# A change to a kernel

A Trainium2 kernel in Tile for eight cores. Each change is traced through the code before it is run; then its result is given, and at the end why.

## The inputs

From the reference program:

~~~python
D_MODEL = 1024
BATCH = 1
SEQ = 2048
DEPTH = 1
GDN_HEAD_DIM = 128
GDN_WIDTH = D_MODEL // 2
GDN_HEADS = GDN_WIDTH // GDN_HEAD_DIM
GDN_CONV = 4
CHUNK = 64
SC_WIDTH = D_MODEL - GDN_WIDTH
SC_GROUPS = 8
SC_CONV = 3
MIX_WIDTH = GDN_WIDTH + SC_WIDTH
IN_COLS = 4 * GDN_WIDTH + 2 * GDN_HEADS + 3 * SC_WIDTH
N_MEM = 256
XATTN_HEADS = 4
XATTN_HEAD_DIM = D_MODEL // XATTN_HEADS
D_FF = ((8 * D_MODEL + 3 * 256 - 1) // (3 * 256)) * 256
EPS = 1e-6
kernel_name = "hybrid_gdn_shortconv_memxattn_block"
_drawn_inputs = setup_float32
def setup_float32(seed: int = 0) -> dict:
    key = jax.random.key(0)
    ks = jax.random.split(key, 24)
    f32 = jnp.float32
    L = DEPTH
    def dense(k, fan_in, shape):
        return jax.random.normal(k, shape, f32) * (fan_in ** -0.5)
    def gain(k, n):
        return 1.0 + 0.02 * jax.random.normal(k, (L, n), f32)
    dt = jnp.exp(jax.random.uniform(ks[5], (L, GDN_HEADS), f32, np.log(1e-3), np.log(1e-1)))
    return {
        "x": jax.random.normal(ks[0], (BATCH, SEQ, D_MODEL), f32),
        "mem": jax.random.normal(ks[1], (BATCH, N_MEM, D_MODEL), f32),
        "norm_mix_g": gain(ks[2], D_MODEL),
        "w_in": dense(ks[3], D_MODEL, (L, D_MODEL, IN_COLS)),
        "conv_qkv_w": dense(ks[4], GDN_CONV, (L, GDN_CONV, 3 * GDN_WIDTH)),
        "a_log": jnp.log(jax.random.uniform(ks[6], (L, GDN_HEADS), f32, 1.0, 16.0)),
        "dt_bias": dt + jnp.log(-jnp.expm1(-dt)),
        "gdn_norm_g": gain(ks[7], GDN_HEAD_DIM),
        "conv_sc_w": dense(ks[8], SC_CONV, (L, SC_CONV, SC_WIDTH)),
        "sc_norm_g": gain(ks[9], SC_WIDTH),
        "w_out": dense(ks[10], MIX_WIDTH, (L, MIX_WIDTH, D_MODEL)),
        "norm_x_g": gain(ks[11], D_MODEL),
        "norm_mem_g": gain(ks[12], D_MODEL),
        "w_xq": dense(ks[13], D_MODEL, (L, D_MODEL, D_MODEL)),
        "w_xk": dense(ks[14], D_MODEL, (L, D_MODEL, D_MODEL)),
        "w_xv": dense(ks[15], D_MODEL, (L, D_MODEL, D_MODEL)),
        "w_xo": dense(ks[16], D_MODEL, (L, D_MODEL, D_MODEL)),
        "norm_ffn_g": gain(ks[17], D_MODEL),
        "w_gate": dense(ks[18], D_MODEL, (L, D_MODEL, D_FF)),
        "w_up": dense(ks[19], D_MODEL, (L, D_MODEL, D_FF)),
        "w_down": dense(ks[20], D_FF, (L, D_FF, D_MODEL)),
        "norm_final_g": 1.0 + 0.02 * jax.random.normal(ks[21], (D_MODEL,), f32),
    }
def setup_float32(seed=0):
    import zlib
    import numpy as np
    out = dict(_drawn_inputs(seed))
    spreads = {}
    factors = {'gdn_norm_g': 7.845,
     'sc_norm_g': 4.825,
     'norm_x_g': 8.0,
     'norm_mem_g': 8.0,
     'norm_ffn_g': 4.748,
     'norm_final_g': 2.747}
    for name, (base, spread) in spreads.items():
        noise = np.random.default_rng([zlib.crc32(name.encode()), seed]).standard_normal(out[name].shape)
        drawn = base * np.exp(spread * noise) if base else spread * noise
        out[name] = __import__('jax').numpy.asarray(drawn.astype(out[name].dtype))
    for name, factor in factors.items():
        out[name] = (out[name] * factor).astype(out[name].dtype)
    return out
def setup_inputs():
    return {k: jnp.asarray(v).astype(jnp.bfloat16) for k, v in setup_float32(0).items()}
~~~

## The kernel

This version passes the check below. Parts that the changes do not touch are left out, as marked.

~~~python
import numpy as np
import ml_dtypes
import concourse.bass as bass
import concourse.tile as tile
from concourse import mybir
from concourse.libnrt import PhysicalAddress, get_dma_mask_from_physical, logical_to_physical_core_id
BF = mybir.dt.bfloat16
F32 = mybir.dt.float32
HF = mybir.dt.float16
AF = mybir.ActivationFunctionType
OP = mybir.AluOpType
AX = mybir.AxisListType
GROUPS = [list(range(8))]
EPS = 1e-6
LEVELS = (2, 4, 8, 16, 32, 64)
def input_shard_spec():
    ab = ("core_a", "core_b")
    return {
        "mem": (None, "hbm", None),
        "w_xq": (None, None, ab),
        "w_xk": (None, None, ab),
        "w_xv": (None, None, ab),
        "w_xo": (None, ab, None),
    }
def _constants():
# ... lines 26 to 28 left out
    c["htab"] = np.tile(np.array([[0.0] + [1.0] * 7]), (128, 1))
# ... lines 30 to 33 left out
    def blk(bs):
        b = i // bs
        return (b[:, None] // 2 == b[None, :] // 2) & (b[:, None] % 2 == 1) & (b[None, :] % 2 == 0)
# ... lines 37 to 48 left out
def kernel(tc, ins, outs):
    nc = tc.nc
    PE, ACT, DVE, POOL, SP = nc.tensor, nc.scalar, nc.vector, nc.gpsimd, nc.sync
    out = outs[0]
    pid = nc.partition_id()
    SIG_SET, LOG_SET, SILU_SET = "sigmoid_and_others", "natural_log_exp_and_others", "silu_and_others"
    TABLED = (AF.Exp, AF.Ln, AF.Sigmoid, AF.Silu)
    phase = {"load": None, "uses": []}
    def order(later, earlier):
        tc.add_manual_dep(later.ins, earlier.ins.name,
                          mybir.DependencyInfo(mybir.DependencyClass.NoSync, mybir.DependencyReason.DATA),
                          reason="table order")
    def act_phase(name):
        load = ACT.preload_act_table_set(name)
        for u in phase["uses"]:
            order(load, u)
        if phase["load"] is not None:
            order(load, phase["load"])
        phase["load"], phase["uses"] = load, []
    def act(o, i, f, **kw):
        r = ACT.activation(out=o, in_=i, func=f, **kw)
        if f in TABLED:
            order(r, phase["load"])
            phase["uses"].append(r)
        return r
    def mm(o, l, r, start, stop):
        return PE.matmul(o, l, r, start=start, stop=stop, skip_group_check=True)
    def tt(o, a, b, op, eng=None):
        return (eng or DVE).tensor_tensor(out=o, in0=a, in1=b, op=op)
    def stt(o, a, s, b, op0, op1, **kw):
        return DVE.scalar_tensor_tensor(out=o, in0=a, scalar=s, in1=b, op0=op0, op1=op1, **kw)
    def ts(o, a, s1, op0, s2=None, op1=None, eng=None):
        kw = {} if op1 is None else {"op1": op1}
        return (eng or DVE).tensor_scalar(out=o, in0=a, scalar1=s1, scalar2=s2, op0=op0, **kw)
    from contextlib import ExitStack
    with ExitStack() as es:
        es.enter_context(tc.manual_schedule(engines={mybir.EngineType.PE}))
        P = es.enter_context(tc.sbuf_pool(name="persist", bufs=1))
        WIN = es.enter_context(tc.sbuf_pool(name="win", bufs=6))
        PS = es.enter_context(tc.psum_pool(name="ps", bufs=1))
        def pst(name="mm", bufs=4, shape=(128, 512), dt=F32):
            return PS.tile(list(shape), dt, name=name, tag=name, bufs=bufs)
        early_pool = tc.sbuf_pool(name="early", bufs=1)
        E_ = early_pool.__enter__()
        scratch = P.tile([128, 16384], HF, name="scratch", tag="AB", bufs=1)
        def carve(o, n):
            return scratch[:, o:o + n]
        x = ins["x"]
        xt = P.tile([128, 2, 1024], BF, name="xt")
        xh = E_.tile([3, 1024], BF, name="xh", tag="blk", bufs=2)[:]
# ... lines 99 to 106 left out
        ctile = P.tile([128, call.shape[1]], BF, name="ctile")
# ... lines 108 to 113 left out
        rowsa = E_.tile([56, 128], BF, name="rowsa")
        rowsb = E_.tile([41, 128], BF, name="rowsb")
        pos = {}
        def row_load(tile_, base, r0, nm, n, eng):
            src = ins[nm]
            flat = src[0, :] if len(src.shape) == 2 else src[0, :, :].flatten()
            eng.dma_start(out=tile_[r0:r0 + n, :], in_=flat.rearrange("(r p) -> r p", p=128))
            pos[nm] = base + r0
# ... lines 122 to 125 left out
        def load_win(c0, eng=SP):
            t = WIN.tile([128, 8, 512], BF, name="win")
            for k2 in range(2):
                eng.dma_start(out=t[:, 4 * k2:4 * k2 + 4, :], in_=winv[:, 4 * k2:4 * k2 + 4, c0:c0 + 512])
            return t
        wab = E_.tile([128, 8, 8], BF, name="wab")
        SP.dma_start(out=wab[:], in_=winv[:, :, 2048:2056])
        SP.dma_start(out=ctile[:, 136:], in_=cdram[:, 136:])
        wk, wq, wv = [load_win(c0) for c0 in (512, 0, 1024)]
        memt = E_.tile([128, 1024], BF, name="memt")
        SP.dma_start(out=memt[:], in_=ins["mem"][0, :, :])
        wqk = WIN.tile([128, 8, 512], BF, name="win")
        wvo = WIN.tile([128, 8, 512], BF, name="win")
        for nm, dst, c0 in (("w_xk", wqk, 256), ("w_xq", wqk, 0), ("w_xv", wvo, 0)):
            SP.dma_start(out=dst[:, :, c0:c0 + 256], in_=ins[nm][0, :, :].rearrange("(k p) n -> p k n", p=128))
        wo = E_.tile([128, 2, 1024], BF, name="wo")
        SP.dma_start(out=wo[:], in_=ins["w_xo"][0, :, :].rearrange("(k p) n -> p k n", p=128))
        wz, wc, wh, wb = [load_win(c0) for c0 in (1536, 2568, 3080, 2056)]
        adt = E_.tile([128, 8], BF, name="adt")
        POOL.dma_start(out=adt[:, 0:4], in_=ins["a_log"][0:1, :].to_broadcast([128, 4]))
        POOL.dma_start(out=adt[:, 4:8], in_=ins["dt_bias"][0:1, :].to_broadcast([128, 4]))
# ... lines 147 to 153 left out
        ones = P.tile([128, 128], BF, name="ones")
        DVE.memset(ones[:], 1.0)
        idh = P.tile([128, 128], HF, name="idh")
        DVE.tensor_copy(idh[:], identb)
        ident = idh[:]
        nident = P.tile([128, 128], HF, name="nident")
        triu = E_.tile([128, 128], F32, name="triu")
        onesf = E_.tile([128, 128], F32, name="onesf")
        POOL.memset(onesf[:], 1.0)
        ts(nident[:], ident, -1.0, OP.mult, eng=POOL)
        YN = []
# ... lines 165 to 172 left out
        mhalf = P.tile([128, 1], F32, name="mhalf")
        DVE.memset(mhalf[:], -0.5)
        epst = P.tile([128, 1], F32, name="epst")
        DVE.memset(epst[:], EPS)
        eps = epst[:, 0:1]
        onet = P.tile([128, 1], F32, name="onet")
# ... lines 179 to 183 left out
        vecs = P.tile([128, 97], F32, name="vecs")
        def vec(nm, j):
            return vecs[:, pos[nm] + j:pos[nm] + j + 1]
        junk = P.tile([128, 1024], BF, name="junk")
        junk2 = carve(13312, 1024)
        def sum_squares(src, n, name, parts=128, eng=None):
            ss = P.tile([parts, 1], F32, name="ss_" + name)
            if eng is DVE:
                stt(junk2[0:parts, 0:n], src, 1.0, src, OP.mult, OP.mult, accum_out=ss[:])
            else:
                act(junk[0:parts, 0:n], src, AF.Square, accum_out=ss[:])
            return ss
        def rstd_of(ss, n, name, parts=128):
            v = P.tile([parts, 1], F32, name="v_" + name)
            ts(v[:], ss, 1.0 / n, OP.mult, EPS, OP.add, eng=POOL)
            r = P.tile([parts, 1], F32, name="r_" + name)
            tt(r[:], v[:], mhalf[0:parts, :], OP.pow, POOL)
            return r
        def rstd_log(ss, n, name):
            l = P.tile([128, 1], F32, name="l_" + name)
            act(l[:], ss, AF.Ln, scale=1.0 / n, bias=eps)
            r = P.tile([128, 1], F32, name="r_" + name)
            act(r[:], l[:], AF.Exp, scale=-0.5)
            return r
        kdg = carve(14336, 2048).rearrange("p (m t) -> p m t", m=16)
        xnT = E_.tile([128, 8, 260], HF, name="xnT")
# ... lines 210 to 216 left out
        ss3 = E_.tile([128, 3], F32, name="ss3")
        DVE.memset(ss3[:], 1.0)
        hmask = E_.tile([128, 1], F32, name="hmask")
# ... lines 220 to 227 left out
        l3 = E_.tile([128, 3], F32, name="l3")
        act(l3[:], ss3[:], AF.Ln, scale=1.0 / 1024, bias=eps)
        r3 = E_.tile([128, 3], F32, name="r3")
        act(r3[:], l3[:], AF.Exp, scale=-0.5)
        dg = []
        for t in range(2):
            d = P.tile([128, 128], HF, name="dg%d" % t)
            ts(d[:], ident, r3[:, t:t + 1], OP.mult)
            dg.append(d)
        dgh = E_.tile([3, 3], HF, name="dgh")
# ... lines 238 to 248 left out
        sm = lambda n, w, dt=F32: P.tile([128, w], dt, name=n)
# ... lines 250 to 253 left out
        ab = E_.tile([128, 2, 8], F32, name="ab")
# ... lines 255 to 257 left out
        nabs = E_.tile([128, 2, 8], F32, name="nabs")
        stt(nabs[:], ab[:], -1.0, ab[:], OP.mult, OP.min)
        e1 = E_.tile([128, 2, 8], F32, name="e1")
        act(e1[:], nabs[:], AF.Exp)
        l1 = E_.tile([128, 2, 8], F32, name="l1")
# ... lines 263 to 267 left out
        sp_ = E_.tile([128, 2, 4], F32, name="sp_")
        stt(sp_[:], ab[:, :, 0:4], 0.0, l1[:, :, 0:4], OP.max, OP.add)
        lnb = E_.tile([128, 2, 4], F32, name="lnb")
        stt(lnb[:], ab[:, :, 4:8], 0.0, l1[:, :, 4:8], OP.min, OP.subtract)
        gneg = E_.tile([128, 2, 4], F32, name="gneg")
# ... lines 273 to 275 left out
        qk = E_.tile([128, 4, 2, 2, 128], HF, name="qk")
        vT = E_.tile([128, 4, 2, 128], HF, name="vT")
        def project(win, m, dst, c0=0, n=259):
            ps = pst("mm", 4)
            for k in range(8):
                mm(ps[:, 0:n], win[:, k, m * 128:(m + 1) * 128], xnT[:, k, c0:c0 + n], k == 0, k == 7)
            if dst is not None:
                act(dst, ps[:, 0:n], AF.Copy)
            return ps
        def conv_start(win, m, wbase):
            src = E_.tile([128, 260], F32, name="prt", bufs=4)
            ps = project(win, m, src[:, 0:259])
            acc = E_.tile([128, 256], F32, name="acc", bufs=8)
            act(acc[:], ps[:, 0:256], AF.Copy, scale=vec("conv_qkv_w", wbase + m))
            return src, acc, wbase + m
        def conv_taps(st, taps=(1, 2, 3)):
            src, acc, j = st
            for tap in taps:
                stt(acc[:], src[:, tap:tap + 256], vec("conv_qkv_w", tap * 12 + j), acc[:], OP.mult, OP.add)
        def conv_finish(st, dst, sqs=None):
            acc = st[1]
            sg = E_.tile([128, 256], F32, name="sgm", bufs=3)
            act(sg[:], acc[:], AF.Sigmoid)
            a3 = acc[:].rearrange("p (c t) -> p c t", c=2)
            s3 = sg[:].rearrange("p (c t) -> p c t", c=2)
            tt(dst, s3, a3, OP.mult, POOL)
            if sqs is not None:
                sq = E_.tile([128, 2, 128], BF, name="sq", bufs=4)
                tt(sq[:], dst, dst, OP.mult, POOL)
                sqs.append(sq)
        def square_sums(sqs):
            pss = pst("gd", 4)
            for m, sq in enumerate(sqs):
                for c in range(2):
                    mm(pss[:, c * 4 + m:c * 4 + m + 1], sq[:, c, :], ones[:, 0:1], True, True)
            return pss
        def split_rows(src, n, name):
            rsp = E_.tile([128, 2, n], HF, name="rsp" + name)
            ts(rsp[:, 0, :], src, 0.25, OP.mult)
            stt(rsp[:, 1, :], src, 0.25, rsp[:, 0, :], OP.mult, OP.subtract)
            return rsp
        def rows_of(rsp, n, name):
            p = pst("gd", 4, (128, 512), HF)
            PE.transpose(p[0:2 * n, 0:128], rsp[:].rearrange("p a b -> p (a b)"), ident)
            return p
        def rows_copy(p, n, name):
            RT = E_.tile([2 * n, 128], HF, name="RT" + name)
            DVE.tensor_copy(RT[:], p[0:2 * n, 0:128])
            return RT
        sqk, kprt = [], []
        def k_project(m):
            kprt.append(E_.tile([128, 260], HF, name="kprt", bufs=2))
            project(wk, m, kprt[m][:, 0:259])
        def k_conv(m):
            pc = pst("mm", 4)
            for tap in range(4):
                mm(pc[:, 0:256], kdg[:, 4 * m + tap, :], kprt[m][:, tap:tap + 256], tap == 0, tap == 3)
            sg = E_.tile([128, 256], F32, name="sgm", bufs=3)
            act(sg[:], pc[:, 0:256], AF.Sigmoid)
            dst = qk[:, m, :, 0, :]
            tt(dst, pc[:, 0:256].rearrange("p (c t) -> p c t", c=2), sg[:].rearrange("p (c t) -> p c t", c=2), OP.mult)
            sq = E_.tile([128, 2, 128], BF, name="sq", bufs=4)
            tt(sq[:], dst, dst, OP.mult)
            sqk.append(sq)
        k_project(0)
        k_project(1)
# ... lines 342 to 344 left out
        mm(plam[:, 8:16], onesf[:], gv, True, True)
        lam = sm("lam", 16)
        DVE.tensor_copy(lam[:], plam[:, 0:16])
        lamc, laml = lam[:, 0:8], lam[:, 8:16]
        lb8 = sm("lb8", 8)
        tt(lb8[:], lamc, lnbv, OP.add)
        k_project(2)
        k_conv(1)
# ... lines 353 to 360 left out
        b4 = lambda a: a.unsqueeze(1).to_broadcast([128, 4, 128])
        r4 = lambda a: a.rearrange("p (h j) -> p h j", h=4)
        def fill(n):
            for _ in range(n):
                if fillers:
                    fillers.popleft()()
        sqq = []
        def q_piece(m):
            st = conv_start(wq, m, 0)
            conv_taps(st)
            conv_finish(st, qk[:, m, :, 1, :], sqq)
        def v_piece(m):
            st = conv_start(wv, m, 8)
            conv_taps(st)
            conv_finish(st, vT[:, m])
        zg = E_.tile([128, 4, 256], HF, name="zg")
        def z_piece(m):
            zc = E_.tile([128, 260], F32, name="prt", bufs=4)
            project(wz, m, zc[:, 0:256], 3, 256)
            th = E_.tile([128, 256], F32, name="sgm", bufs=3)
            act(th[:], zc[:, 0:256], AF.Sigmoid)
            tt(zg[:, m, :], zc[:, 0:256], th[:], OP.mult, POOL)
        mixT = P.tile([128, 8, 256], HF, name="mixT")
        sc = {}
        def c_piece(m):
            sc["c"] = E_.tile([128, 260], F32, name="prt", bufs=4)
            project(wc, m, sc["c"][:, 0:259])
        def h_piece(m):
            ps = project(wh, m, None)
            ch = E_.tile([128, 260], F32, name="ch", bufs=2)
            tt(ch[:, 0:259], ps[:, 0:259], sc["c"][:, 0:259], OP.mult)
            acc = E_.tile([128, 256], F32, name="sacc", tag="acc", bufs=8)
            act(acc[:], ch[:, 1:257], AF.Copy, scale=vec("conv_sc_w", m))
            for tap in range(1, 3):
                stt(acc[:], ch[:, 1 + tap:257 + tap], vec("conv_sc_w", tap * 4 + m), acc[:], OP.mult, OP.add)
            sc[m] = acc
        def b_piece(m):
            ps2 = project(wb, m, None, 3, 256)
            y = E_.tile([128, 256], HF, name="y", bufs=4)
            tt(y[:], ps2[:, 0:256], sc[m][:], OP.mult)
            ysq = E_.tile([128, 256], BF, name="ysq", bufs=4)
            act(ysq[:], y[:], AF.Square)
            sc["y", m] = (y, ysq)
        def y_norm(m):
            y, ysq = sc["y", m]
            pn = pst("gd", 4)
            mm(pn[:, 0:256], C["g64"], ysq[:], True, True)
            yl = E_.tile([128, 256], F32, name="yl", tag="acc", bufs=8)
            act(yl[:], pn[:, 0:256], AF.Ln, scale=1.0 / 64, bias=eps)
            yr = E_.tile([128, 256], HF, name="yr", bufs=2)
            act(yr[:], yl[:], AF.Exp, scale=-0.5)
            stt(mixT[:, 4 + m, :], y[:], vec("sc_norm_g", m), yr[:], OP.mult, OP.mult)
        from functools import partial
        memT = E_.tile([128, 8, 128], HF, name="memT")
        KT = E_.tile([128, 2, 128], HF, name="KT")
        VT = E_.tile([128, 2, 128], HF, name="VT")
        WqT = E_.tile([128, 2, 8, 128], BF, name="WqT")
        absend = E_.tile([128, 2048], HF, name="absend")
        g16 = sm("g16", 8)
        def mem_transpose():
            ts(g16[:], vecs[:, pos["norm_x_g"]:pos["norm_x_g"] + 8], 1.0 / 16, OP.mult)
            for k4 in range(2):
                pt = pst("mm", 4)
                for k in range(4):
                    kk = 4 * k4 + k
                    mm(pt[:, k * 128:(k + 1) * 128], memt[:, kk * 128:(kk + 1) * 128], dgm[:], True, True)
                j = pos["norm_mem_g"] + 4 * k4
                tt(memT[:, 4 * k4:4 * k4 + 4, :], r4(pt[:]), bc4(vecs[:, j:j + 4]), OP.mult)
        def mem_kv(dst, src, c0):
            ps = pst("mm", 4)
            for d in range(2):
                for k in range(8):
                    mm(ps[:, d * 128:(d + 1) * 128], src[:, k, c0 + d * 128:c0 + (d + 1) * 128], memT[:, k, :], k == 0, k == 7)
            act(dst[:], ps[:, 0:256].rearrange("p (d m) -> p d m", d=2), AF.Copy)
        def mem_wq():
            for d in range(2):
                for k4 in range(2):
                    pt = pst("mm", 4, (128, 512), BF)
                    for k in range(4):
                        PE.transpose(pt[:, k * 128:(k + 1) * 128], wqk[:, 4 * k4 + k, d * 128:(d + 1) * 128], identb)
                    act(WqT[:, d, 4 * k4:4 * k4 + 4, :], r4(pt[:]), AF.Copy)
        def mem_a():
            for k4 in range(2):
                ps = pst("mm", 4)
                for k in range(4):
                    for d in range(2):
                        mm(ps[:, k * 128:(k + 1) * 128], WqT[:, d, 4 * k4 + k, :], KT[:, d, :], d == 0, d == 1)
                tt(absend[:, k4 * 512:(k4 + 1) * 512].rearrange("p (k m) -> p k m", k=4), r4(ps[:]),
                   bc4(g16[:, 4 * k4:4 * k4 + 4]), OP.mult)
        def mem_b():
            for n in range(2):
                ps = pst("mm", 4)
                for d in range(2):
                    mm(ps[:], VT[:, d, :], wo[:, d, n * 512:(n + 1) * 512], d == 0, d == 1)
                act(absend[:, 1024 + n * 512:1024 + (n + 1) * 512], ps[:], AF.Copy)
        mem_pieces = [mem_transpose, mem_wq, partial(mem_kv, KT, wqk, 256), partial(mem_kv, VT, wvo, 0), mem_a, mem_b]
        seq = [mem_pieces[0], partial(v_piece, 1), mem_pieces[1], partial(v_piece, 2), mem_pieces[2],
               partial(v_piece, 3), mem_pieces[3]]
        seq += [mem_pieces[4], partial(z_piece, 0), mem_pieces[5]] + [partial(z_piece, m) for m in range(1, 4)]
        for m in range(4):
            seq += [partial(c_piece, m), partial(h_piece, m)]
        fillers.extend(seq + [partial(b_piece, m) for m in range(4)])
        q0 = conv_start(wq, 0, 0)
        k_conv(3)
        act_phase(LOG_SET)
        q1 = conv_start(wq, 1, 0)
        pss = square_sums(sqk)
        lssk = sm("lssk", 8)
        act(lssk[:], pss[:, 0:8], AF.Ln, bias=eps)
        conv_taps(q0, (1, 2))
        R = E_.tile([128, 16], F32, name="R")
        lr = sm("lr", 8)
        ts(lr[:], lssk[:], -0.5, OP.mult)
        tt(R[:, 8:16], lr[:], lamc, OP.subtract)
        tt(R[:, 0:8], lr[:], lb8[:], OP.add)
        rsp = split_rows(R[:], 16, "k")
        es4 = E_.tile([128, 4, 8], F32, name="es4")
        POOL.tensor_copy(es4[:, 0, :], R[:, 0:8])
        tt(es4[:, 1, :], R[:, 8:16], laml, OP.add, POOL)
        POOL.tensor_copy(es4[:, 2, :], lnbv)
        POOL.tensor_copy(es4[:, 3, :], laml)
        q2 = conv_start(wq, 2, 0)
        prow = rows_of(rsp, 16, "k")
        conv_taps(q0, (3,))
        RT = rows_copy(prow, 16, "k")
        sel = lambda n, k: selt[n][0:k, :].unsqueeze(2).to_broadcast([k, 4, 128])
        selcol = lambda n, k, h: selt[n][0:k, h:h + 1].to_broadcast([k, 128])
        A, T, U, Es = [], [], [], []
        pks = []
        for c in range(2):
            pk = pst("gd", 4)
            for h in range(4):
                mm(pk[:, h * 128:(h + 1) * 128], qk[:, h, c, 0, :], qk[:, h, c, 0, :], True, True)
            pks.append(pk)
        for c in range(2):
            pe_ = pst("gd", 4)
            mm(r4(pe_[:]), identb, b4(C["nega"]), True, False)
            mm(r4(pe_[:]), RT[:], sel("sa%d" % c, 32), False, False)
            for h in range(4):
                mm(pe_[:, h * 128:(h + 1) * 128], selcol("sk%d" % c, 32, h), RT[:], False, h == 3)
            E = E_.tile([128, 4, 128], HF, name="E", bufs=2)
            act(E[:], r4(pe_[:]), AF.Exp)
            Es.append(E)
        sc4 = E_.tile([128, 4, 8], F32, name="sc4")
        act(sc4[:], es4[:], AF.Exp)
        conv_taps(q1)
        for c in range(2):
            a_ = carve(8192 + 512 * c, 512).rearrange("p (h j) -> p h j", h=4)
            t_ = carve(9216 + 512 * c, 512).rearrange("p (h j) -> p h j", h=4)
            u_ = carve(10240 + 512 * c, 512).rearrange("p (h j) -> p h j", h=4)
            tt(a_[:], r4(pks[c][:]), Es[c][:], OP.mult)
            tt(t_[:], a_[:], b4(C["m1"]), OP.mult)
            tt(t_[:], t_[:], b4(ident), OP.add)
            A.append(a_); T.append(t_); U.append(u_)
        q3 = conv_start(wq, 3, 0)
        v0 = conv_start(wv, 0, 8)
        pus = []
        for c in range(2):
            pu = pst("gd", 4, (128, 512), HF)
            for h in range(4):
                PE.transpose(pu[:, h * 128:(h + 1) * 128], T[c][:, h, :], ident)
            pus.append(pu)
        act(U[0][:], r4(pus[0][:]), AF.Copy)
        act(U[1][:], r4(pus[1][:]), AF.Copy)
        conv_taps(q2)
        act_phase(SIG_SET)
        conv_finish(q0, qk[:, 0, :, 1, :], sqq)
        conv_finish(q1, qk[:, 1, :, 1, :], sqq)
        ssm = sum_squares(memt[:], 1024, "mem")
        rmem = rstd_of(ssm[:], 1024, "mem")
        dgm = E_.tile([128, 128], HF, name="dgm")
        ts(dgm[:], ident, rmem[:, 0:1], OP.mult)
        region.close()
        conv_finish(q2, qk[:, 2, :, 1, :], sqq)
        conv_taps(q3)
        conv_finish(q3, qk[:, 3, :, 1, :], sqq)
        conv_taps(v0)
        conv_finish(v0, vT[:, 0])
        def token_side(c, j, src, slot, dst):
            p = pst("gd", 4, (128, 512), HF)
            for h in range(4):
                PE.transpose(p[:, h * 128:(h + 1) * 128], src(h), ident)
            for s_, d in zip(j, dst):
                tt(d, r4(p[:]), bc4(s_), OP.mult)
        rhs = [carve(6144 + 1024 * c, 1024).rearrange("p (h j) -> p h j", h=4) for c in range(2)]
        KD = [carve(11264 + 512 * c, 512).rearrange("p (h j) -> p h j", h=4) for c in range(2)]
        QD = [E_.tile([128, 4, 128], HF, name="qd%d" % c) for c in range(2)]
        WU = [E_.tile([128, 4, 256], HF, name="wu%d" % c) for c in range(2)]
        for bs in LEVELS:
            nb = 64 // bs
            v = lambda ap: ap.rearrange("p (n s b) -> p n s b", s=2, b=bs)
            v4 = lambda ap: ap.rearrange("p h (n s b) -> p h n s b", s=2, b=bs)
            with tc.high_priority():
                for c in range(2):
                    py = pst("gd", 4)
                    for h in range(4):
                        mm(py[:, h * 64:(h + 1) * 64], A[c][:, h, :], v(U[c][:, h, :])[:, :, 1, :], True, True)
                    yn = YN[c][bs]
                    tt(v4(yn)[:, :, :, 1, :], py[:, 0:256].rearrange("p (h n b) -> p h n b", h=4, b=bs),
                       C["my%d" % bs].rearrange("p (n b) -> p n b", b=bs).unsqueeze(1).to_broadcast([128, 4, nb, bs]),
                       OP.mult)
            fill(1)
            with tc.high_priority():
                for c in range(2):
                    yn = YN[c][bs]
                    pu = pst("gd", 4)
                    for h in range(4):
                        mm(pu[:, h * 64:(h + 1) * 64], T[c][:, h, :], v(yn[:, h, :])[:, :, 1, :], True, True)
                    if bs < 64:
                        for h in range(4):
                            o = pu[:, 256 + h * 64:256 + (h + 1) * 64]
                            tf = v(T[c][:, h, :])[:, :, 0, :]
                            mm(o, yn[:, h, :], tf, True, False)
                            mm(o, ident, tf, False, True)
                    us = v4(U[c][:])[:, :, :, 1, :]
                    tt(us, pu[:, 0:256].rearrange("p (h n b) -> p h n b", h=4, b=bs), us, OP.add)
                    if bs < 64:
                        act(v4(T[c][:])[:, :, :, 0, :], pu[:, 256:512].rearrange("p (h n b) -> p h n b", h=4, b=bs),
                            AF.Copy)
            fill(1)
            if bs == 16:
                for c in range(2):
                    token_side(c, (sc4[:, 0, 4 * c:4 * c + 4], sc4[:, 1, 4 * c:4 * c + 4]),
                               lambda h: qk[:, h, c, 0, :], None, (rhs[c][:, :, 0:128], KD[c][:]))
        fill(1)
        act_phase(LOG_SET)
        hp = tc.high_priority()
        hp.__enter__()
        pssq = square_sums(sqq)
        lssq = sm("lssq", 8)
        act(lssq[:], pssq[:, 0:8], AF.Ln, bias=eps)
        lrq = sm("lrq", 8)
        ts(lrq[:], lssq[:], -0.5, OP.mult, float(-0.5 * np.log(128.0)), OP.add)
        rho = sm("rho", 8)
        tt(rho[:], lrq[:], lamc, OP.add)
        erho = sm("erho", 8)
        act(erho[:], rho[:], AF.Exp)
        rspq = split_rows(rho[:], 8, "q")
        hp.__exit__(None, None, None)
# ... lines 600 to 603 left out
        hp.__exit__(None, None, None)
        fill(1)
        hp = tc.high_priority()
        hp.__enter__()
        for c in range(2):
            for hh in range(2):
                pw = pst("gd", 4)
                for h2 in range(2):
                    h = 2 * hh + h2
                    mm(pw[:, h2 * 256:(h2 + 1) * 256], U[c][:, h, :], rhs[c][:, h, :], True, True)
                src = pw[:].rearrange("p (h e) -> p h e", h=2)
                if hh:
                    act(WU[c][:, 2 * hh:2 * hh + 2, :], src, AF.Copy)
                else:
                    DVE.tensor_copy(WU[c][:, 2 * hh:2 * hh + 2, :], src)
        hp.__exit__(None, None, None)
        fill(1)
        hp = tc.high_priority()
        hp.__enter__()
        M1 = E_.tile([128, 4, 128], HF, name="M1")
        B1 = E_.tile([128, 4, 128], HF, name="B1")
        M2T = E_.tile([128, 4, 128], HF, name="M2T")
        for hh in range(2):
            pm = pst("gd", 4)
            for h2 in range(2):
                h = 2 * hh + h2
                mm(pm[:, h2 * 256:(h2 + 1) * 256], KD[0][:, h, :], WU[0][:, h, :], True, True)
            for h2 in range(2):
                h = 2 * hh + h2
                stt(M1[:, h, :], ident, sc4[:, 3, h:h + 1], pm[:, h2 * 256:h2 * 256 + 128], OP.mult, OP.subtract)
            act(B1[:, 2 * hh:2 * hh + 2, :], pm[:].rearrange("p (h e) -> p h e", h=2)[:, :, 128:256], AF.Copy)
        pm2 = pst("gd", 4)
        for h in range(4):
            mm(pm2[:, h * 128:(h + 1) * 128], WU[1][:, h, 0:128], KD[1][:, h, :], True, True)
        for h in range(4):
            stt(M2T[:, h, :], ident, sc4[:, 3, 4 + h:5 + h], pm2[:, h * 128:(h + 1) * 128], OP.mult, OP.subtract)
        hp.__exit__(None, None, None)
        fill(2)
        hp = tc.high_priority()
        hp.__enter__()
        send = carve(12288, 1024).rearrange("p (h j) -> p h j", h=4)
        pmt, pbt = pst("gd", 4), pst("gd", 4)
        for h in range(4):
# ... lines 647 to 649 left out
            mm(pbt[:, sl], KD[1][:, h, :], WU[1][:, h, 128:256], False, True)
        act(send[:, :, 0:128], r4(pmt[:]), AF.Copy)
        DVE.tensor_copy(send[:, :, 128:256], r4(pbt[:]))
        hp.__exit__(None, None, None)
        recv = E_.tile([128, 8, 1024], HF, name="recv")
        with tc.collective(replica_groups=GROUPS, shared_outs=[recv[:]], sems=1) as cc:
# ... lines 656 to 658 left out
            cc.wait_inc(rs_, 16, acquire=[recv[:]])
        fill(2)
        AB = P.tile([128, 8, 2048], HF, name="AB", tag="AB")
        with tc.collective(replica_groups=GROUPS, shared_outs=[AB[:]], sems=1) as cc:
# ... lines 663 to 666 left out
        for c in range(2):
            token_side(c, (erho[:, 4 * c:4 * c + 4],), lambda h: qk[:, h, c, 1, :], None, (QD[c][:],))
        fill(1)
        AT_ = []
        for c in range(2):
# ... lines 672 to 674 left out
            pt_ = pst("gd", 4)
            mm(r4(pt_[:]), identb, b4(C["negt"]), True, False)
            mm(r4(pt_[:]), RT[:], sel("sk%d" % c, 32), False, False)
            for h in range(4):
                mm(pt_[:, h * 128:(h + 1) * 128], selcol("sr%d" % c, 16, h), RTq[:], False, h == 3)
            ET = E_.tile([128, 4, 128], HF, name="E", bufs=2)
            act(ET[:], r4(pt_[:]), AF.Exp)
            at = E_.tile([128, 4, 128], HF, name="at%d" % c)
            tt(at[:], r4(pk[:]), ET[:], OP.mult)
            AT_.append(at)
        fill(1)
        PT = E_.tile([128, 4, 2, 128], HF, name="PT")
        P2 = E_.tile([128, 4, 128], HF, name="P2")
        for c in range(2):
            pp = pst("gd", 4)
            for h in range(4):
                sl = slice(h * 128, (h + 1) * 128)
                mm(pp[:, sl], WU[c][:, h, 0:128], AT_[c][:, h, :], True, False)
                mm(pp[:, sl], QD[c][:, h, :], nident[:], False, True)
            act(PT[:, :, 0, :] if c == 0 else P2[:], r4(pp[:]), AF.Copy, scale=-1.0)
        fill(1)
        pp = pst("gd", 4)
        for h in range(4):
            mm(pp[:, h * 128:(h + 1) * 128], M1[:, h, :], P2[:, h, :], True, True)
        act(PT[:, :, 1, :], r4(pp[:]), AF.Copy)
        fill(99)
        Sh = E_.tile([128, 8, 4, 128], HF, name="Sh")
        rv = recv[:].rearrange("p r (h e) -> p r h e", h=4)
        DVE.memset(Sh[:, 0], 0.0)
        DVE.tensor_copy(Sh[:, 1], rv[:, 0, :, 128:256])
        for r in range(1, 7):
            if 1 <= r <= 4:
                y_norm(r - 1)
            for hh in range(2):
                ps = pst("gd", 4)
                hs = slice(2 * hh, 2 * hh + 2)
                mm(ps[:, 0:256], ident, rv[:, r, hs, 128:256], True, False)
                for h2 in range(2):
                    h = 2 * hh + h2
                    mm(ps[:, h2 * 128:(h2 + 1) * 128], rv[:, r, h, 0:128], Sh[:, r, h, :], False, h2 == 1)
                src = ps[:, 0:256].rearrange("p (h e) -> p h e", h=2)
                if hh:
                    DVE.tensor_copy(Sh[:, r + 1, hs], src)
                else:
                    act(Sh[:, r + 1, hs], src, AF.Copy)
        Sin = E_.tile([128, 4, 128], HF, name="Sin")
        DVE.tensor_copy(Sin[:].rearrange("p h e -> p (h e)").unsqueeze(1),
# ... lines 722 to 724 left out
        for n in range(2):
            t = WIN.tile([128, 8, 512], BF, name="win")
            SP.dma_start(out=t[:], in_=wov[:, :, n * 512:(n + 1) * 512])
            wout.append(t)
        pwo = {}
        def wout_part(t, n, ks):
            if (t, n) not in pwo:
                pwo[t, n] = pst("mm", 4)
            for k in ks:
                mm(pwo[t, n][:], mixT[:, k, t * 128:(t + 1) * 128], wout[n][:, k, :], k == 4, k == 3)
        pos_, osqs, ozs = [], [], []
        for hh in range(2):
            po = pst("gd", 4)
            for h2 in range(2):
                h = 2 * hh + h2
                o0, o1 = po[:, h2 * 256:h2 * 256 + 128], po[:, h2 * 256 + 128:h2 * 256 + 256]
                mm(o0, WU[0][:, h, 128:256], AT_[0][:, h, :], h2 == 0, False)
                mm(o1, WU[1][:, h, 128:256], AT_[1][:, h, :], False, False)
                mm(o1, B1[:, h, :], P2[:, h, :], False, False)
                mm(po[:, h2 * 256:(h2 + 1) * 256], Sin[:, h, :], PT[:, h].rearrange("p c t -> p (c t)"), False, h2 == 1)
            osq = E_.tile([128, 512], BF, name="osq", bufs=2)
            act(osq[:], po[:], AF.Square)
            oz = E_.tile([128, 512], HF, name="oz", bufs=2)
            tt(oz[:], po[:], zg[:, 2 * hh:2 * hh + 2, :].rearrange("p h t -> p (h t)"), OP.mult)
            osqs.append(osq); ozs.append(oz)
        wout_part(0, 0, range(4, 8))
        for hh in range(2):
            pn = pst("gd", 4)
            mm(pn[:], ones[:], osqs[hh][:], True, True)
            ol = E_.tile([128, 512], F32, name="ol", tag="blk", bufs=2)
            act(ol[:], pn[:], AF.Ln, scale=1.0 / 128, bias=eps)
            orr = E_.tile([128, 512], HF, name="orr", bufs=2)
            act(orr[:], ol[:], AF.Exp, scale=-0.5)
            stt(mixT[:, 2 * hh:2 * hh + 2, :].rearrange("p h t -> p (h t)"), ozs[hh][:], vec("gdn_norm_g", 0), orr[:],
                OP.mult, OP.mult)
# ... lines 760 to 763 left out
        L = es.enter_context(tc.sbuf_pool(name="late", bufs=1, reuse_waits="tile"))
        FW = es.enter_context(tc.sbuf_pool(name="ffw", bufs=14, reuse_waits="tile"))
# ... lines 766 to 769 left out
        for f in range(11):
            pair = []
            for src in (wg, wu_):
                t = FW.tile([128, 8, 256], BF, name="fw")
                SP.dma_start(out=t[:], in_=src[:, :, f * 256:(f + 1) * 256])
                pair.append(t)
            fws.append(pair)
        wds = []
        for f in range(11):
            t = FW.tile([128, 2, 1024], BF, name="fw")
            SP.dma_start(out=t[:], in_=wd[:, 2 * f:2 * f + 2, :])
            wds.append(t)
        gfin = L.tile([128, 1024], BF, name="gfin")
        SP.dma_start(out=gfin[:], in_=ins["norm_final_g"][:].unsqueeze(0).to_broadcast([128, 1024]))
        h1 = L.tile([128, 2, 1024], HF, name="h1")
        h2 = L.tile([128, 2, 1024], HF, name="h2")
        hT = L.tile([128, 8, 256], HF, name="hT")
        pr = L.tile([128, 2, 4, 256], HF, name="pr")
        prT = L.tile([128, 8, 256], HF, name="prT")
        fT = L.tile([128, 8, 256], HF, name="fT")
# ... lines 790 to 792 left out
        def evac(dst, src):
            cp[0] += 1
            if cp[0] % 2:
                DVE.tensor_copy(dst, src)
            else:
                act(dst, src, AF.Copy)
        def h1_done(t):
            for n in range(2):
                nsl = slice(n * 512, (n + 1) * 512)
                wout_part(t, n, range(4))
                tt(h1[:, t, nsl], pwo[t, n][:], xt[:, t, nsl], OP.add)
            rx[t] = rstd_log(sum_squares(h1[:, t, :], 1024, "h1%d" % t)[:], 1024, "h1%d" % t)
        def h1_transpose(t):
            for k4 in range(2):
                pt = pst("gd", 4, (128, 512), HF)
                for k in range(4):
                    kk = 4 * k4 + k
                    PE.transpose(pt[:, k * 128:(k + 1) * 128], h1[:, t, kk * 128:(kk + 1) * 128], ident)
                evac(hT[:, 4 * k4:4 * k4 + 4, t * 128:(t + 1) * 128], r4(pt[:]))
        smx = []
        for t in range(2):
            smx.append([L.tile([128, 4], F32, name="%s%d" % (n, t)) for n in ("rmax", "nb_", "sums", "rec")])
            drec[t] = L.tile([128, 4, 128], HF, name="drec%d" % t)
        def scores(t, n):
            rmax, nb_, sums, rec = smx[t]
            ps = pst("mm", 4)
            for k in range(8):
                mm(ps[:], hT[:, k, t * 128:(t + 1) * 128], AB[:, 4 * n:4 * n + 4, k * 128:(k + 1) * 128], k == 0, k == 7)
            s3 = ps[:].rearrange("p (h m) -> p h m", h=2)
            DVE.reduce_max(rmax[:, 2 * n:2 * n + 2], s3, axis=AX.X)
            ts(nb_[:, 2 * n:2 * n + 2], rmax[:, 2 * n:2 * n + 2], rx[t][:, 0:1], OP.mult, -1.0, OP.mult)
            for h in range(2):
                hh = 2 * n + h
                act(pr[:, t, hh, :], s3[:, h, :], AF.Exp, scale=rx[t][:, 0:1], bias=nb_[:, hh:hh + 1],
                    accum_out=sums[:, hh:hh + 1])
            DVE.reciprocal(rec[:, 2 * n:2 * n + 2], sums[:, 2 * n:2 * n + 2])
            for h in range(2):
                hh = 2 * n + h
                ts(drec[t][:, hh, :], ident, rec[:, hh:hh + 1], OP.mult)
        def probs_transpose(t, n):
            if True:
                pt = pst("gd", 4)
                for j in range(4):
                    r = 4 * n + j
                    mm(pt[:, j * 128:(j + 1) * 128], pr[:, t, r // 2, (r % 2) * 128:(r % 2) * 128 + 128],
                       drec[t][:, r // 2, :], True, True)
                evac(prT[:, 4 * n:4 * n + 4, t * 128:(t + 1) * 128], r4(pt[:]))
        ssh2 = [sm("ssh2%d" % t, 2) for t in range(2)]
        def attend(t, n):
            nsl = slice(n * 512, (n + 1) * 512)
            ps = pst("mm", 4)
            for r in range(8):
                mm(ps[:], prT[:, r, t * 128:(t + 1) * 128], AB[:, r, 1024 + n * 512:1024 + (n + 1) * 512], r == 0, r == 7)
            tt(h2[:, t, nsl], ps[:], h1[:, t, nsl], OP.add)
            act(junk[:, nsl], h2[:, t, nsl], AF.Square, accum_out=ssh2[t][:, n:n + 1])
        def h2_norm(t):
            s = sm("sh2%d" % t, 1)
            tt(s[:], ssh2[t][:, 0:1], ssh2[t][:, 1:2], OP.add, POOL)
            rf = rstd_of(s[:], 1024, "h2%d" % t)
            dgf = L.tile([128, 128], HF, name="dgf", bufs=2)
            ts(dgf[:], ident, rf[:, 0:1], OP.mult)
            for k4 in range(2):
                pt = pst("gd", 4)
                for k in range(4):
                    kk = 4 * k4 + k
                    mm(pt[:, k * 128:(k + 1) * 128], h2[:, t, kk * 128:(kk + 1) * 128], dgf[:], True, True)
                j = pos["norm_ffn_g"] + 4 * k4
                tt(fT[:, 4 * k4:4 * k4 + 4, t * 128:(t + 1) * 128], r4(pt[:]), bc4(vecs[:, j:j + 4]), OP.mult)
        h1_done(0)
        h1_done(1)
        h1_transpose(0)
        scores(0, 0)
        h1_transpose(1)
        scores(0, 1)
        scores(1, 0)
        probs_transpose(0, 0)
        scores(1, 1)
        act_phase(SILU_SET)
        probs_transpose(0, 1)
        attend(0, 0)
        probs_transpose(1, 0)
        attend(0, 1)
        probs_transpose(1, 1)
        attend(1, 0)
        h2_norm(0)
        attend(1, 1)
        hff = L.tile([128, 22, 256], BF, name="hff")
        def gate_up(f, c0, n):
            ps = pst("mm", 4)
            for gu in range(2):
                wt = fws[f // 2][gu]
                for k in range(8):
                    mm(ps[:, gu * n:(gu + 1) * n], wt[:, k, (f % 2) * 128:(f % 2) * 128 + 128], fT[:, k, c0:c0 + n], k == 0, k == 7)
            sg = L.tile([128, 256], BF, name="sg", bufs=3)
            act(sg[:, 0:n], ps[:, 0:n], AF.Silu)
            tt(hff[:, f, c0:c0 + n], ps[:, n:2 * n], sg[:, 0:n], OP.mult)
        for f in range(3):
            gate_up(f, 0, 128)
        h2_norm(1)
        gate_up(3, 0, 128)
        for f in range(4):
            gate_up(f, 128, 128)
        for f in range(4, 22):
            gate_up(f, 0, 256)
        act_phase(LOG_SET)
        every = P.tile([128, 2, 8, 1024], BF, name="every", tag="AB", bufs=1)
        for t in range(2):
            for r in range(8):
                POOL.memset(every[:, t, r], 0.0)
        ov = out[0, :, :].rearrange("(r t p) d -> t p r d", r=8, t=2)
        fg = L.tile([128, 2, 1024], HF, name="fg")
        ob = L.tile([128, 2, 1024], BF, name="ob")
        with tc.collective(replica_groups=GROUPS, shared_outs=[every[:]], sems=2) as cc:
            for t in range(2):
                tsl = slice(t * 128, (t + 1) * 128)
                parts = ((0, 512), (512, 512)) if t == 0 else ((0, 512), (512, 384), (896, 128))
                ssp = sm("ssp%d" % t, 3)
                bias = None
                for i, (c0, n) in enumerate(parts):
                    pd = pst("mm", 4)
                    nsl = slice(c0, c0 + n)
                    for f in range(22):
                        mm(pd[:, 0:n], hff[:, f, tsl], wds[f // 2][:, f % 2, nsl], f == 0, f == 21)
                    fin = L.tile([128, 512], F32, name="fin", bufs=2)
                    tt(fin[:, 0:n], pd[:, 0:n], h2[:, t, nsl], OP.add)
                    act(junk[:, nsl], fin[:, 0:n], AF.Square, accum_out=ssp[:, i:i + 1])
                    tt(fg[:, t, nsl], fin[:, 0:n], gfin[:, nsl], OP.mult)
                    if i < len(parts) - 1:
                        nbias = sm("bias%d%d" % (t, i), 1)
                        ts(nbias[:], ssp[:, i:i + 1], 1.0 / 1024, OP.mult, eps if bias is None else bias, OP.add)
                        bias = nbias[:, 0:1]
                lf, rfin = sm("lf%d" % t, 1), sm("rfin%d" % t, 1)
                act(lf[:], ssp[:, len(parts) - 1:len(parts)], AF.Ln, scale=1.0 / 1024, bias=bias)
                act(rfin[:], lf[:], AF.Exp, scale=-0.5)
                ts(ob[:, t, :], fg[:, t, :], rfin[:, 0:1], OP.mult)
                for arm in tc.SwitchCoreId([mybir.EngineType.Pool]):
                    me = arm.logical % 8
# ... lines 930 to 940 left out
~~~

## The check

Each version is built for the chip and then run in the instruction-level simulator with its race detector on. The run must end, and the outputs must be finite and agree with the reference within bounds. A version can fail by a data race, a semaphore race, a deadlock, NaN or inf, wrong values, a read of memory that it has not written, or a refusal by the build. The simulator fills memory that was never written with NaN and refuses most reads of bytes that still belong to an earlier tile. Tile gives a tile its slot at its first write; tiles of one tag take their slots in the order in which the code first writes them, while other ready work may be reordered; a deadlock over slots is found when the kernel is built.

## Change 1, to the kernel above

~~~diff
--- before.py
+++ after.py
@@ -480,6 +480,9 @@
         POOL.tensor_copy(es4[:, 2, :], lnbv)
         POOL.tensor_copy(es4[:, 3, :], laml)
         q2 = conv_start(wq, 2, 0)
+        q3 = conv_start(wq, 3, 0)
+        ssm = sum_squares(memt[:], 1024, "mem")
+        rmem = rstd_of(ssm[:], 1024, "mem")
         prow = rows_of(rsp, 16, "k")
         conv_taps(q0, (3,))
         RT = rows_copy(prow, 16, "k")
@@ -504,6 +507,8 @@
         sc4 = E_.tile([128, 4, 8], F32, name="sc4")
         act(sc4[:], es4[:], AF.Exp)
         conv_taps(q1)
+        dgm = E_.tile([128, 128], HF, name="dgm")
+        ts(dgm[:], ident, rmem[:, 0:1], OP.mult)
         for c in range(2):
             a_ = carve(8192 + 512 * c, 512).rearrange("p (h j) -> p h j", h=4)
             t_ = carve(9216 + 512 * c, 512).rearrange("p (h j) -> p h j", h=4)
@@ -512,24 +517,18 @@
             tt(t_[:], a_[:], b4(C["m1"]), OP.mult)
             tt(t_[:], t_[:], b4(ident), OP.add)
             A.append(a_); T.append(t_); U.append(u_)
-        q3 = conv_start(wq, 3, 0)
         v0 = conv_start(wv, 0, 8)
-        pus = []
         for c in range(2):
             pu = pst("gd", 4, (128, 512), HF)
             for h in range(4):
                 PE.transpose(pu[:, h * 128:(h + 1) * 128], T[c][:, h, :], ident)
-            pus.append(pu)
-        act(U[0][:], r4(pus[0][:]), AF.Copy)
-        act(U[1][:], r4(pus[1][:]), AF.Copy)
+            act(U[c][:], r4(pu[:]), AF.Copy)
+            if c == 0:
+                fill(1)
         conv_taps(q2)
         act_phase(SIG_SET)
         conv_finish(q0, qk[:, 0, :, 1, :], sqq)
         conv_finish(q1, qk[:, 1, :, 1, :], sqq)
-        ssm = sum_squares(memt[:], 1024, "mem")
-        rmem = rstd_of(ssm[:], 1024, "mem")
-        dgm = E_.tile([128, 128], HF, name="dgm")
-        ts(dgm[:], ident, rmem[:, 0:1], OP.mult)
         region.close()
         conv_finish(q2, qk[:, 2, :, 1, :], sqq)
         conv_taps(q3)
@@ -845,10 +844,20 @@
                 mm(ps[:], prT[:, r, t * 128:(t + 1) * 128], AB[:, r, 1024 + n * 512:1024 + (n + 1) * 512], r == 0, r == 7)
             tt(h2[:, t, nsl], ps[:], h1[:, t, nsl], OP.add)
             act(junk[:, nsl], h2[:, t, nsl], AF.Square, accum_out=ssh2[t][:, n:n + 1])
+        rh2 = [None, None]
+        def h2_rstd(t):
+            nb2, l2, r2 = sm("nb2%d" % t, 1), sm("l2%d" % t, 1), sm("r2%d" % t, 1)
+            if t:
+                ts(nb2[:], ssh2[t][:, 0:1], ssh2[t][:, 1:2], OP.add, 1.0 / 1024, OP.mult, eng=POOL)
+                ts(l2[:], nb2[:], eps, OP.add, mhalf[:, 0:1], OP.pow, eng=POOL)
+                rh2[t] = l2
+            else:
+                ts(nb2[:], ssh2[t][:, 0:1], 1.0 / 1024, OP.mult, eps, OP.add)
+                act(l2[:], ssh2[t][:, 1:2], AF.Ln, scale=1.0 / 1024, bias=nb2[:, 0:1])
+                act(r2[:], l2[:], AF.Exp, scale=-0.5)
+                rh2[t] = r2
         def h2_norm(t):
-            s = sm("sh2%d" % t, 1)
-            tt(s[:], ssh2[t][:, 0:1], ssh2[t][:, 1:2], OP.add, POOL)
-            rf = rstd_of(s[:], 1024, "h2%d" % t)
+            rf = rh2[t]
             dgf = L.tile([128, 128], HF, name="dgf", bufs=2)
             ts(dgf[:], ident, rf[:, 0:1], OP.mult)
             for k4 in range(2):
@@ -867,15 +876,17 @@
         scores(1, 0)
         probs_transpose(0, 0)
         scores(1, 1)
-        act_phase(SILU_SET)
         probs_transpose(0, 1)
         attend(0, 0)
         probs_transpose(1, 0)
         attend(0, 1)
+        h2_rstd(0)
+        act_phase(SILU_SET)
         probs_transpose(1, 1)
         attend(1, 0)
         h2_norm(0)
         attend(1, 1)
+        h2_rstd(1)
         hff = L.tile([128, 22, 256], BF, name="hff")
         def gate_up(f, c0, n):
             ps = pst("mm", 4)
@@ -886,13 +897,13 @@
             sg = L.tile([128, 256], BF, name="sg", bufs=3)
             act(sg[:, 0:n], ps[:, 0:n], AF.Silu)
             tt(hff[:, f, c0:c0 + n], ps[:, n:2 * n], sg[:, 0:n], OP.mult)
-        for f in range(3):
+        for f in range(4):
             gate_up(f, 0, 128)
         h2_norm(1)
-        gate_up(3, 0, 128)
-        for f in range(4):
+        gate_up(4, 0, 128)
+        for f in range(5):
             gate_up(f, 128, 128)
-        for f in range(4, 22):
+        for f in range(5, 22):
             gate_up(f, 0, 256)
         act_phase(LOG_SET)
         every = P.tile([128, 2, 8, 1024], BF, name="every", tag="AB", bufs=1)
~~~

### Trace

1. The diff, hunk by hunk.
 - a) `q3 = conv_start(wq, 3, 0)`, `ssm` and `rmem` move up behind `q2` (tags prt, acc, mm; `junk`, `ss_mem`, `v_mem`, `r_mem`).
 - b) `dgm` moves ahead of the A/T/U loop.
 - c) `act(U[c])` runs inside the transpose loop, and a `fill(1)` runs after c = 0; the old blocks are removed.
 - d) `h2_rstd` is new (`nb2`, `l2`, `r2`, `rh2`); `h2_norm` takes `rh2[t]` and loses its own sum and `rstd_of`.
 - e) `act_phase(SILU_SET)` moves after `attend(0, 1)` and `h2_rstd(0)`; `h2_rstd(1)` follows `attend(1, 1)`.
 - f) The `gate_up` half-width range grows from 4 to 5.

2. Hunk a, slots. Tag prt has `bufs=4`: q0, q1, q2, q3 take slots 0 to 3. v0 is the fifth and takes q0's slot. Do q0's last readers depend on anything behind v0? The last is `conv_taps(q0, (3,))`, a DVE operation that reads only `src`, `vecs` and `acc`. That line stands before v0 and needs no later matmul. Next, v_piece(1) takes q1's slot, read by `conv_taps(q1)`, which is also earlier. Tag acc has 8 slots: q0 to q3 and v0 use 5, v1 to v3 make 8, and the ninth (an h_piece `sacc`) comes after q0's `conv_finish`. No cycle.

3. Hunk a, PSUM. Tag mm has 4 slots; q3's `ps` is read by two ACT copies, then free, with no dependence on later PE work. `prow`, two `pk` and one `pe_` fill gd's four; the second `pe_` reuses `prow` after `rows_copy`, printed earlier. This order of gd tiles is unchanged.

4. Hunk a, `sum_squares(memt...)`. `memt` comes from its own `SP.dma_start` into a bufs=1 tile, so the load waits on no slot. `act(junk...)` uses `AF.Square`, which is not in `TABLED`; the result goes to `ss_mem`, POOL computes v and `pow`. Both `mhalf` and `memt` are written far earlier. Operands are the same as before the move, on the same engines. `junk` is a shared tile whose orderings Tile derives.

5. Hunk b and the new `fill(1)`. Which piece is popped? `fillers` starts with `mem_pieces[0]`, `mem_transpose`. It reads `memt`, `dgm`, `vecs`, and writes `g16` and `memT`. `dgm` as a Python name is bound before the loop, so the closure finds it, and its DVE write is traced before the matmul. Chain: memt DMA, ACT Square, POOL, DVE, PE. None of these waits for a PE instruction behind the fill: the two mm tiles are evacuated by DVE `tt` into `memT`, a once-written tile. PE in code order may stall there, but it is not held for ever.

6. Does the shift by one break a table phase? The pieces number 7 + 6 + 8 + 4 = 25. Old: the 12 fills in LEVELS took 0 to 11 and the `fill(1)` before `act_phase(LOG_SET)` took 12 (z3). New: LEVELS takes 1 to 12, ending with z3, and that fill takes c0. The Sigmoid pieces v1, v2, v3 (indices 1, 3, 5) and z0 to z3 (8, 10, 11, 12) all lie between SIG and LOG. The early piece 0 has no tabled function. c and h pieces keep alternating, so `sc["c"]` is read by its own h_piece. `mem_b` (index 9) still precedes the second collective, and `fill(99)` still drains all b_pieces before `y_norm`.

7. Hunk c. `pu` for c = 0 is evacuated to U[0] before the second transposes are traced; U and T regions differ (10240 against 9216). T[0] is written by `tt` before its transpose. The removed list `pus` has no other printed reader. `region` is opened in unseen lines; `ssm` and `dgm` were already inside it, and the popped piece allocates only from P, E_ and PS.

8. Hunk d, t = 0. After `attend(0, 0)` and `attend(0, 1)` both columns of `ssh2[0]` are written. nb2 = s0/1024 + eps; Ln(s1/1024 + nb2) takes nb2 as its [128, 1] bias; Exp with scale -0.5 yields rsqrt(mean + eps). This is the same value as before. The mix of immediate and pointer scalar on DVE matches `nbias` in form, and the pointer is F32. Ln and Exp depend on the LOG load, since SILU is now requested afterwards.

9. Hunk d, t = 1. Is the POOL form legal and right? nb2 = (s0 + s1)·(1/1024), then (nb2 + eps)^-0.5, with `eps` and `mhalf[:, 0:1]` both F32 [128, 1] in SBUF. POOL touches no PSUM here. The printed code has shown POOL `tensor_scalar` with immediates and POOL `pow` in a `tensor_tensor`; pow as a second op with two pointer scalars on POOL is new. The Trainium skill's scalar rule, that two [P, 1] scalars must share a dtype, is given for the Vector engine and is met; the skill does not say whether POOL takes this form. This stays a small risk of refusal. POOL feeding POOL: nb2 is written and read on the same partitions, so each of the eight cores reads its own 16; the skill's stale-read warning concerns other cores' partitions, and Tile places the waits.

10. `r2` for t = 1 is created and never written. With the slot given at first write, nothing reads it. Names nb20, nb21, l20, l21, r20, r21 are distinct from the printed ones, such as `nb_0` and `l_h10`, so no tag in bufs=1 pool P is shared.

11. Hunk e. The SILU load is ordered after all `uses`, now including Ln and Exp of `h2_rstd(0)`, which depend on `attend(0, 1)` and not on any Silu. Silu calls come in `gate_up`, after the load. `h2_rstd(1)` uses no table. `rh2[0]` is set before `h2_norm(0)`, and `rh2[1]` before `h2_norm(1)`. No cycle and no wrong table.

12. Hunk f. First halves: f = 0 to 3, then 4; second halves: f = 0 to 4; full width: 5 to 21. All 22 rows of `hff` get both halves. First halves read fT columns 0 to 127 from `h2_norm(0)`; columns 128 to 255 are read after `h2_norm(1)`. Weight slots: 14 hold pairs 0 to 6; f up to 4 touches pairs 0 to 2 before the second halves, so PE never needs pair 7 before pair 0's last read at `gate_up(1, 128, 128)`. The mm rotation is freed by Silu and `tt` as before. `_constants` is partly left out, and no new constant is used.

13. Weighing. Slots, table phases, coverage and values close on printed lines. The riskiest new access is the early `mem_transpose` read of `dgm`, closed by `ts(dgm[:], ident, rmem[:, 0:1], OP.mult)` placed before the loop. The remaining doubt is the POOL `tensor_scalar` with pow, a possible refusal only. The forecast is a pass.

Verdict before the run: it passes the check (chance of passing: 87 in 100).

### Result

The version was refused by the build.

~~~text
AssertionError: tensor_scalar on nc.gpsimd: op0=add and op1=pow must each be one of bypass, add, subtract, mult, max, min, is_equal, is_gt, is_ge, is_le, is_lt, the Pool engine's TENSOR_SCALAR op set (neuron-cc: NCC_IXCG966 "Instruction engine check failed (Pool)"; a bit-vector op pair is a Vector-engine-only form there, NCC_IBIR766). not_equal and the bit-vector ops run on nc.vector.tensor_scalar; divide, pow, mod and abs_max on neither engine's tensor_scalar
~~~

## Trying a fix

Step 9 named this risk: in `h2_rstd`, for t = 1, the second Pool `ts` is the message's `op0=add and op1=pow`. The repair must keep pow on Pool, as `rstd_of` does with `tensor_tensor`; no other printed `ts` uses pow.

~~~diff
--- before.py
+++ after.py
@@ -850,6 +850,7 @@
             if t:
                 ts(nb2[:], ssh2[t][:, 0:1], ssh2[t][:, 1:2], OP.add, 1.0 / 1024, OP.mult, eng=POOL)
-                ts(l2[:], nb2[:], eps, OP.add, mhalf[:, 0:1], OP.pow, eng=POOL)
-                rh2[t] = l2
+                ts(l2[:], nb2[:], EPS, OP.add, eng=POOL)
+                tt(r2[:], l2[:], mhalf[:], OP.pow, POOL)
+                rh2[t] = r2
             else:
                 ts(nb2[:], ssh2[t][:, 0:1], 1.0 / 1024, OP.mult, eps, OP.add)
~~~

The add keeps an allowed op, and the power runs as the Pool `tensor_tensor` that `rstd_of` already uses, so the value is again (mean + EPS)^-0.5. The tile `r2` for t = 1 is now written, at four bytes per partition. The earlier Pool `ts` with a pointer scalar passed the same call check. What remains is a fault hidden behind the refusal, most likely in the early `fill(1)` or the left-out lines. Chance of passing: 88 in 100.

The patched version passed the check.

The run confirms that the refusal is gone and that the whole version passes; it tests no hunk of the change alone, and the patched version was not run on a chip. The patch cures the fault. It gives up the two-instruction Pool form, since t = 1 takes three again. "The repair must keep pow on Pool" is too strong: the `else` arm forms the same power with Ln and Exp.

## Why change 1 failed

The rule comes from the build's message: each op of a `tensor_scalar` has to be in that instruction's own op set on its engine, and pow is in neither Pool's nor the Vector engine's. Moving the call to DVE would therefore meet the same rule. A `tensor_tensor` is not restricted by that message. Before the change, `h2_norm` took its power from `rstd_of`, whose `ts` holds only mult and add and whose pow is a separate `tt`.

On a chip. The build refuses this version, so no program exists and nothing reaches a chip.

The trace in hindsight. Step 9 found the form at fault, "pow as a second op with two pointer scalars on POOL is new", and then left it as "a small risk of refusal". Step 13 called it "a possible refusal only", though the check counts a refusal by the build as a failure, and forecast a pass. The code showed POOL `tensor_scalar` without pow and POOL `tensor_tensor` with pow; neither covers pow inside `tensor_scalar`. The printed hint was `rstd_of`, which keeps pow in a `tt` of its own, with a `mhalf` tile for it. That split alone proves nothing, but no `tensor_scalar` printed in the passing kernel uses pow.

Step 9 tested the operands, by their dtypes, memory and partitions, and the message objects to the op, not to the operands. Step 10's remark that `r2` is never written for t = 1 was true of that version; the patched version writes it. The run of the patched version showed no second fault.

To carry over. When a change puts a new op, such as a power, into a `tensor_scalar`, check each op against the op set of that instruction on that engine: by the build's message pow is on neither Pool's nor the Vector engine's `tensor_scalar`, though the passing code uses it in a Pool `tensor_tensor`.
